# A change to a kernel

A Trainium2 kernel in raw Bass. Each change is traced through the code before it is run; then its result is given, and at the end why.

## The inputs

From the reference program:

~~~python
D_MODEL = 1024
BATCH = 1
SEQ = 128
DEPTH = 2
DEC_BATCH = 1
DEC_SEQ = 512
PAST_LEN = 128
GRID_W = 64
N_SSM_LAYERS = (DEPTH + 1) // 2
N_ATTN_LAYERS = DEPTH // 2
EPS = 1e-6
F_FLOOR = 1e-30
SSD_D_INNER = D_MODEL
SSD_HEAD_DIM = 64
SSD_HEADS = SSD_D_INNER // SSD_HEAD_DIM
SSD_GROUPS = 2
SSD_HPG = SSD_HEADS // SSD_GROUPS
SSD_STATE = 128
SSD_XBC = SSD_D_INNER + 2 * SSD_GROUPS * SSD_STATE
SSD_CONV = 3
SSD_CHUNK = 128
HG_D = D_MODEL
HG_HEAD_DIM = 128
HG_HEADS = HG_D // HG_HEAD_DIM
HG_CHUNK = 32
SSM_IN = SSD_D_INNER + SSD_XBC + 2 * SSD_HEADS + 5 * HG_D
ATTN_HEADS = 16
ATTN_KV_HEADS = 4
ATTN_GROUP = ATTN_HEADS // ATTN_KV_HEADS
ATTN_HEAD_DIM = D_MODEL // ATTN_HEADS
ATTN_IN = (ATTN_HEADS + 2 * ATTN_KV_HEADS) * ATTN_HEAD_DIM
ATTN_BLOCK = 128
ROPE_THETA = 10000.0
FFN_DIM = 2816
FFN_CONV = 3
kernel_name = 'hybrid_ssd_hgrn2_gqa_diffusion_step'
~~~

## The kernel

This version passes the check below. Parts that the changes do not touch are left out, as marked.

~~~python
from contextlib import ExitStack
import numpy as np
import concourse.bass as bass
from concourse import mybir
F32 = mybir.dt.float32
F32R = mybir.dt.float32r
U8 = mybir.dt.uint8
ALU = mybir.AluOpType
ACT = mybir.ActivationFunctionType
AX_X = mybir.AxisListType.X
P = 128
D_MODEL = 1024
# ... lines 13 to 18 stand in the diff
EPS = 1e-6
F_FLOOR = 1e-30
HEADS_SSD, SSD_P, SSD_GROUPS = 16, 64, 2
HPG = HEADS_SSD // SSD_GROUPS
HG_HEADS, HG_SET = 8, 4
LEVELS = 7
ATTN_HEADS, KV_HEADS, HD = 16, 4, 64
FFN_T = 2816 // P
FFN_H = FFN_T // 2
RING = 4
ADA_RING = 2
N_ADA = 2 * 6 * KT
ADA_FIRST = 2 * KT
CP = NT + 1
UP = NT + 3
# ... lines 34 to 36 left out
SMALL = {}
# ... lines 38 to 42 left out
IDENT, ONES, GT, LT, LE, GE, BD64, ROT = range(8)
# ... lines 44 to 47 left out
        tiles.append((kind, i, [(slot, k, k) for k in range(KT)]))
# ... lines 49 to 51 left out
        for half in range(2):
# ... lines 53 to 57 left out
                tiles.append(("down", (layer, half, m), t))
# ... lines 59 to 75 left out
    for half in (1, 0):
# ... lines 77 to 90 left out
LAST_TILE = {}
for _t, (_k, _i, _kts) in enumerate(TILES):
    for _s, _, _ in _kts:
        LAST_TILE[_s] = _t
MID_SLOTS = [_s for _s in range(N_SLOTS) if TILES[LAST_TILE[_s]][2][-1][0] != _s]
MID_COUNT = {_s: _n + 1 for _n, _s in enumerate(MID_SLOTS)}
FIRST_OF = {}
# ... lines 98 to 104 left out
NORMS = [8] + [1] * 8 + [8] + [8, 8, 8, 8] + [1] * 12 + [8, 8, 8]
N_ADALN0, N_HG, N_SSD, N_RES0, N_FFN0, N_RES1, N_ATT, N_QK, N_RES2, N_FFN1, N_RES3 = 0, 1, 9, 10, 11, 12, 13, 14, 26, 27, 28
NORM_BASE = [sum(NORMS[:i]) for i in range(len(NORMS) + 1)]
# ... lines 108 to 110 left out
ATT_UNITS = [(h, b) for h in range(ATTN_HEADS) for b in range(TT)]
def hybrid_step(nc, x, cond_small, consts, masks8, rope, s_ssd, s_hg, cache_k, cache_v, wstream, wada,
                y_out, k_out, v_out, ssd_out, hg_out):
    yssd_dram = nc.dram_tensor("yssd_scratch", [P, KT * NT], F32).ap()
    with ExitStack() as ctx:
        def sb(name, shape, dt=F32, stack=ctx):
            return stack.enter_context(nc.sbuf_tensor(name, shape, dt))
        def sem(name):
            return ctx.enter_context(nc.semaphore(name))
        ring = sb("ring", [P, RING, KT, P])
        adaring = sb("adaring", [P, ADA_RING, KT, P])
        whi = sb("whi", [P, 2, KT, P], F32R)
        wlo = sb("wlo", [P, 2, KT, P], F32R)
        hh = sb("hh", [P, KT, NT], F32R)
        hl = sb("hl", [P, KT, NT], F32R)
        ybuf = sb("ybuf", [P, KT, NT])
        sq = sb("sq", [P, 2, NT + 2])
        rt = sb("rt", [P, NT])
        rb = sb("rb", [P, NT])
        wk = sb("wk", [P, 4, NT + 4])
        cm = sb("cm", [P, 8, P])
# ... lines 132 to 134 left out
        condT = sb("condT", [P, KT, 2])
        scal = sb("scal", [P, 6, KT, 2])
        lbt = sb("lbt", [P, 4, 2 * KT])
        def par(name, a=None, b=None):
            lo, hi = SMALL[name]
            return small[:, lo:hi] if a is None else small[:, lo + a:lo + (a + 1 if b is None else b)]
        with ExitStack() as ph:
# ... lines 142 to 154 left out
            dtw = sb("dtw", [P, 3, TT, 32], F32, ph)
            eal = sb("eal", [P, 32], F32, ph)
            dect = sb("dect", [P, 4, TT, HPG], F32, ph)
            wdec = sb("wdec", [P, 2, TT, HPG], F32, ph)
        with ExitStack() as ph:
            qs = sb("qs", [P, HG_SET, NT], F32, ph)
            fg = sb("fg", [P, 2, HG_SET, NT], F32, ph)
            kg = sb("kg", [P, 2, HG_SET, NT], F32, ph)
            vtok = sb("vtok", [P, TT, HG_SET * P], F32, ph)
# ... lines 164 to 168 left out
        ktok = wk[:, 2:4, 0:HG_SET * P].rearrange("p d (h t) -> p d h t", h=HG_SET)
        mask_in = ybuf[:, 0:2].rearrange("p f t -> p (f t)")[:, 0:2 * LEVELS * 64 + P]
# ... lines 171 to 191 stand in the diff
            return pg[:, a % 2, 768:770]
        small_in = sem("small_in")
        x_in = sem("x_in")
        x_again = sem("x_again")
        w_loaded = [sem(f"w_loaded{i}") for i in range(RING)]
        ada_loaded = [sem(f"ada_loaded{i}") for i in range(ADA_RING)]
        whi_ready = sem("whi_ready")
        wlo_ready = sem("wlo_ready")
        part_used = sem("part_used")
        tile_ready = sem("tile_ready")
        tile_free = [sem(f"tile_free{i}") for i in range(2)]
        cond_ready = sem("cond_ready")
        ada_ready = sem("ada_ready")
# ... lines 205 to 210 stand in the diff
        aff_ready = sem("aff_ready")
        h_ready = sem("h_ready")
# ... lines 213 to 215 left out
        g_ready = sem("g_ready")
        dt_abs = sem("dt_abs")
        dt_log = sem("dt_log")
        dt_ready = sem("dt_ready")
# ... lines 220 to 242 left out
        lb_e = sem("lb_e")
# ... lines 244 to 264 left out
        mx_ready = sem("mx_ready")
        pe_exp = sem("pe_exp")
        pr_ready = sem("pr_ready")
        pt_ready = sem("pt_ready")
# ... lines 269 to 291 left out
            return mod[:, i, c:c + 1]
        @block.sync
# ... lines 294 to 306 stand in the diff
                    sp.wait_ge(wlo_ready, s - RING + 1)
                sp.dma_start(ring[:, s % RING], wstream[s]).then_inc(w_loaded[s % RING], 16)
# ... lines 309 to 317 left out
                    load_ada(a)
                    at += 1
# ... lines 320 to 367 stand in the diff
                else:
                    last.then_inc(tile_ready, 1)
# ... lines 370 to 397 stand in the diff
                        o = (2 * d + n) * TT * HPG
                        last = nc.tensor.matmul(ps[:, 2, o:o + TT * HPG].rearrange("p (t h) -> p t h", t=TT),
# ... lines 400 to 504 left out
            def ffn(layer):
                for half in range(2):
                    t0 = FIRST_OF[("gate", (layer, half * FFN_H))]
                    for i in range(2 * FFN_H):
                        gemm(t0 + i, h_base=H_BASE["ffn0" if layer == 0 else "ffn1"] if not half and not i else None)
# ... lines 510 to 531 stand in the diff
                t += 1
                if h == 0:
# ... lines 534 to 550 left out
            for i in range(14 + 2):
# ... lines 552 to 555 left out
                if 2 <= i <= 13:
                    j = i - 2
                    pe.wait_ge(qk_norm, j + 1)
                    if j:
                        pe.wait_ge(rope_done, j)
# ... lines 561 to 566 stand in the diff
            pe.wait_ge(tr_done, 16)
            for b in range(2):
                pe.wait_ge(tile_free[b], freed(b, FIRST_OF["aout"]))
# ... lines 570 to 582 left out
            def att_out(u):
                h, b = ATT_UNITS[u]
                kv, r = h // (ATTN_HEADS // KV_HEADS), HD * (h % 2)
                vt = keys(b)[1]
                pe.wait_ge(pr_ready, u + 1)
                if u:
# ... lines 589 to 595 stand in the diff
                h, b = ATT_UNITS[u]
                kv, r = h // (ATTN_HEADS // KV_HEADS), HD * (h % 2)
                vt = keys(b)[1]
                pe.wait_ge(pt_done, u + 1)
                if u >= 2:
                    pe.wait_ge(ao_done, u - 1)
                for j, v in enumerate(vt):
                    last = nc.tensor.matmul(ps[r:r + HD, 2 + u % 2, 0:P], av[:, v, kv * HD:(kv + 1) * HD],
# ... lines 604 to 616 stand in the diff
                    pe.wait_ge(pe_exp, nu)
                gemm(t + m, h_base=H_BASE["ao"] if m == 0 else None)
# ... lines 619 to 623 left out
        def _(act):
            chain = [0]
            prepped = [0]
            def link(ins):
                chain[0] += 1
                ins.then_inc(ach, 1)
                act.wait_ge(ach, chain[0])
            def prep(t):
                upto = min(TILES[t][2][-1][0] + 2, N_SLOTS)
                for s in range(prepped[0], upto):
                    act.wait_ge(w_loaded[s % RING], 16 * (s // RING + 1))
                    if s >= 2:
                        if s - 2 in MID_COUNT:
                            act.wait_ge(part_used, MID_COUNT[s - 2])
                        else:
                            act.wait_ge(tile_ready, LAST_TILE[s - 2] + 1)
                    nc.scalar.copy(whi[:, s % 2], ring[:, s % RING]).then_inc(whi_ready, 1)
                prepped[0] = max(prepped[0], upto)
            def squares(n, src, waits):
                for i in range(NORMS[n]):
# ... lines 644 to 656 stand in the diff
                    n = k * KT + ft
                    act.wait_ge(t_ready, n + 1)
                    if ft >= 2:
                        act.wait_ge(h_ready, base + ft - 1)
                    for lo, hi, c in SEQS:
                        last = nc.scalar.activation(wk[:, 2 + ft % 2, lo:hi], wk[:, ft % 2, lo:hi], ACT.Identity,
                                                    scale=scal[:, 0, ft, c:c + 1],
                                                    bias=mod_at(layer, 3 * which, ft, c))
                    last.then_inc(aff_ready, 1)
            def arrived(t):
                act.wait_ge(tile_ready, t + 1)
                a = ada_after(t)
                if a is not None:
                    nc.scalar.activation(mod[:, a, :], pada(a), ACT.Identity, bias=par("ada_b", a))
            def conv_in(t, n):
# ... lines 672 to 682 stand in the diff
            def ssd(g):
# ... lines 684 to 686 left out
                for i in range(4):
                    if i == 0:
                        act.wait_ge(conv_done, 6 * (g + 1))
                    last = nc.scalar.activation(ybuf[:, 4 * g + i], xsT[:, i], ACT.Copy,
                                                scale=par("ssd_d", 4 * g + i))
# ... lines 692 to 729 left out
            def ffn(layer):
                n0 = 12 + layer * 4 * FFN_H
                for half in range(2):
                    t0 = FIRST_OF[("gate", (layer, half * FFN_H))]
                    for i in range(2 * FFN_H):
# ... lines 735 to 737 left out
                        if i % 2 == 0:
                            act.wait_ge(conv_ready, n + 1)
                            gi = (2 * layer + half) * FFN_H + i // 2
                            if gi:
                                act.wait_ge(g_ready, gi)
                            nc.scalar.activation(sq[:, 0, 0:CP], wk[:, 2 + n % 2, 0:CP], ACT.Silu).then_inc(conv_done, 1)
                    for m in range(KT):
                        t = t0 + 2 * FFN_H + m
                        prep(t)
                        if half == 0:
                            evac(t, ybuf[:, m])
            nt = lambda t: (tile_free[t % 2], t // 2 + 1)
            act.wait_ge(small_in, 48)
            nc.scalar.activation(condT[:].rearrange("p k c -> p (k c)"), par("cond"), ACT.Silu).then_inc(cond_ready, 1)
            nc.scalar.activation(eal[:], par("a_log"), ACT.Exp).then_inc(lb_e, 1)
            act.wait_ge(lb_d, 1)
            nc.scalar.activation(lbt[:, 1], lbt[:, 0], ACT.Exp).then_inc(lb_e, 1)
            squares(N_ADALN0, lambda i: xT[:, i], lambda i: act.wait_ge(x_in, 16) if i == 0 else None)
            root(N_ADALN0, D_MODEL)
            affine(0, 0, 0, 0)
            t = n = 0
# ... lines 759 to 764 stand in the diff
                    t += 1
                for i in range(6):
                    prep(t)
                    conv_in(t, n)
                    act.wait_ge(conv_ready, n + 1)
                    dst = bcT[:, i] if i < 2 else xsT[:, i - 2]
# ... lines 771 to 784 left out
            for g in range(2):
# ... lines 786 to 794 left out
                for d in range(2):
# ... lines 796 to 811 stand in the diff
            for h in range(KT):
                prep(t)
# ... lines 814 to 844 left out
            for i in range(14):
                t = t0 + i
                prep(t)
                if i < 12:
                    dst = aq[:, i] if i < 8 else ak[:, i - 8, 0:NT]
# ... lines 850 to 860 stand in the diff
            act.wait_ge(tr_ready, 16)
            nc.scalar.copy(tr_evac_k[1], ps[:, 1, :].rearrange("p (k t) -> p k t", k=KV_HEADS)[:, :, 0:HD]).then_inc(tr_done, 1)
            prep(FIRST_OF["aout"] - 1)
            nu = len(ATT_UNITS)
# ... lines 865 to 874 stand in the diff
                if u >= 2:
# ... lines 876 to 886 stand in the diff
            x_squares(N_FFN1, 2)
# ... lines 888 to 890 left out
            for ft in range(KT):
                act.wait_ge(x_ready, 3 * KT + ft + 1)
                act.dma_start(y_out[:, ft], xT[:, ft]).then_inc(y_written, 16)
            act.wait_ge(y_written, 16 * KT)
        @block.vector
        def _(dve):
# ... lines 897 to 899 left out
            def link(ins):
                chain[0] += 1
                ins.then_inc(vch, 1)
                dve.wait_ge(vch, chain[0])
            def prep(t):
                upto = min(TILES[t][2][-1][0] + 2, N_SLOTS)
                for s in range(prepped[0], upto):
                    dve.wait_ge(whi_ready, s + 1)
                    V.tensor_tensor(wlo[:, s % 2], ring[:, s % RING], whi[:, s % 2].bitcast(F32),
                                    ALU.subtract).then_inc(wlo_ready, 1)
                prepped[0] = max(prepped[0], upto)
            def arrived(t):
                dve.wait_ge(tile_ready, t + 1)
                a = ada_after(t)
                if a is not None:
                    V.tensor_scalar(mod[:, a, :], pada(a), par("ada_b", a), None, ALU.add)
# ... lines 916 to 943 left out
            def residual(k, layer, which, n):
# ... lines 945 to 948 left out
                link(V.tensor_tensor(scal[:, 1], mod[:, i:i + KT, :], g, ALU.mult))
                recip(n)
# ... lines 951 to 957 stand in the diff
                                                      op0=ALU.mult, op1=ALU.add)
# ... lines 959 to 963 left out
            def conv(t, n, w, b):
# ... lines 965 to 968 left out
                ins = V.scalar_tensor_tensor(out=c, in0=u[:, 2:CP + 2], scalar=w[2], in1=c, op0=ALU.mult, op1=ALU.add)
# ... lines 970 to 1086 left out
            def ffn(layer):
# ... lines 1088 to 1092 left out
                for half in range(2):
                    t0 = FIRST_OF[("gate", (layer, half * FFN_H))]
                    for i in range(2 * FFN_H):
# ... lines 1096 to 1099 left out
                        if i % 2:
                            gi = i // 2
                            gn = (2 * layer + half) * FFN_H + gi
                            dve.wait_ge(conv_ready, n + 1)
# ... lines 1104 to 1119 stand in the diff
            V.tensor_tensor(lbt[:, 0], par("lb"), par("lb"), ALU.subtract).then_inc(lb_d, 1)
            dve.wait_ge(lb_e, 2)
            link(V.reciprocal(lbt[:, 2], lbt[:, 1]))
            link(V.tensor_tensor(lbt[:, 3], lbt[:, 1], lbt[:, 2], ALU.mult))
            link(V.tensor_tensor(lbt[:, 0], lbt[:, 3], lbt[:, 3], ALU.subtract))
            link(V.tensor_scalar(lbt[:, 1], lbt[:, 0], -1.0, 1.0, ALU.mult, ALU.add))
            for a in range(ADA_FIRST):
                ada(a)
            adaln(0, 0, 0, 0, N_ADALN0)
            pads()
            t = n = 0
# ... lines 1131 to 1141 stand in the diff
                    link(V.scalar_tensor_tensor(out=dtt[:], in0=dtw[:, 0], scalar=0.0, in1=dtw[:, 1],
                                                op0=ALU.max, op1=ALU.add))
                    V.scalar_tensor_tensor(out=adt[:], in0=dtt[:], scalar=-1.0,
                                           in1=eal[:].unsqueeze(1).broadcast_to([P, TT, 32]),
                                           op0=ALU.mult, op1=ALU.mult).then_inc(dt_ready, 1)
                    dve.wait_ge(dt_ready, 1)
# ... lines 1148 to 1166 left out
            for g in range(2):
# ... lines 1168 to 1170 left out
                for d in range(2):
                    for i in range(4):
# ... lines 1173 to 1178 left out
                        V.tensor_scalar(kg[:, d, i], kg[:, d, i], lbt[:, 1, c:c + 1], None,
                                        ALU.mult).then_inc(fk_ready, 1)
                        t += 1
                for i in range(4):
# ... lines 1183 to 1188 stand in the diff
                recip(N_HG + h)
                dve.wait_ge(tile_free[t % 2], t // 2 + 1)
                link(V.tensor_tensor(ybuf[:, h], ybuf[:, h], rb[:], ALU.mult))
                V.scalar_tensor_tensor(out=ybuf[:, h], in0=ybuf[:, h], scalar=par("hg_g", h), in1=wk[:, h % 2, 0:NT],
                                       op0=ALU.mult, op1=ALU.mult).then_inc(og_done, 1)
                t += 1
            dve.wait_ge(tile_ready, t)
# ... lines 1196 to 1207 left out
            for m in range(KT):
                prep(t)
                arrived(t)
# ... lines 1211 to 1217 stand in the diff
            residual(0, 0, 0, N_RES0)
            adaln(1, 0, 1, H_BASE["ffn0"], N_FFN0)
            ffn(0)
            for b in range(2):
                dve.wait_ge(tile_free[b], freed(b, FIRST_OF["aq"]))
# ... lines 1223 to 1245 left out
            prep(FIRST_OF["aout"] - 1)
            nu = len(ATT_UNITS)
# ... lines 1248 to 1260 stand in the diff
                r = HD * (h % 2)
# ... lines 1262 to 1274 stand in the diff
            for m in range(KT):
                t = FIRST_OF["aout"] + m
                prep(t)
# ... lines 1278 to 1284 stand in the diff
            residual(2, 1, 0, N_RES2)
            adaln(3, 1, 1, H_BASE["ffn1"], N_FFN1)
            ffn(1)
            for b in range(2):
                dve.wait_ge(tile_free[b], freed(b, len(TILES)))
            residual(3, 1, 1, N_RES3)
# ... lines 1291 to 1296 stand in the diff
                else:
                    pool.wait_ge(h_ready, KT)
                for d in range(2):
                    G.dma_start(st[:, d, 0 if d == 0 else 3], s_ssd[:, d, 512 * g:512 * (g + 1)]).then_inc(s0_in, 16)
# ... lines 1301 to 1314 left out
            for g in range(2):
# ... lines 1316 to 1319 left out
                for p, pair in enumerate(HG_PAIRS):
                    np_ = g * len(HG_PAIRS) + p
                    for i in range(LEVELS):
                        w = 1 << i
                        for d in range(2):
                            n = (np_ * LEVELS + i) * 2 + d
                            tok = slice(pair[d] * P, (pair[d] + 1) * P)
# ... lines 1327 to 1332 left out
                    if p == 0:
                        pool.wait_ge(hs_done, 8 * g + 2)
                        for d in range(2):
                            G.dma_start(hg_out[:, d, g * HG_SET:(g + 1) * HG_SET], hfin[:, d]).then_inc(hfin_out, 16)
            pool.wait_ge(o_done[0], 10)
            pool.wait_ge(o_done[1], 10)
            pool.wait_ge(hs_done, 16)
            pool.wait_ge(kk_ready, 4 * LEVELS * len(HG_PAIRS))
# ... lines 1341 to 1348 stand in the diff
            G.dma_start(av[:, TT].rearrange("p (k n) -> p k n", k=KV_HEADS), cache_v).then_inc(kv_in, 16)
            G.dma_start(cs[:, 0], rope[:, 0]).then_inc(kv_in, 16)
            G.dma_start(cs[:, 1], rope[:, 1]).then_inc(kv_in, 16)
            pool.wait_ge(tr_done, 16)
            G.dma_start(k_out, kout[:]).then_inc(kv_out, 16)
# ... lines 1354 to 1361 stand in the diff
    base = np_ * (4 + 2 * LEVELS)
    return base + 4 if i == 0 else base + 4 + 2 * (i - 1) + d + 1
def constant_arrays():
# ... lines 1365 to 1372 left out
    cm = np.stack([a.astype(np.float32) for a in mats] + [rot], axis=1)
# ... lines 1374 to 1386 left out
    tok = np.arange(SAMPLE)
    pos = np.stack([tok // 64, tok % 64]).astype(np.float32)
# ... lines 1389 to 1401 left out
    cm, m8, rope = constant_arrays()
# ... lines 1403 to 1420 left out
        if kind in ("conv", "z", "q", "v", "og"):
# ... lines 1422 to 1426 left out
        if kind in ("gate", "val"):
# ... lines 1428 to 1437 left out
    for kind, i, kts in TILES:
# ... lines 1439 to 1444 left out
    wada = np.concatenate([wtiles(v["ada_w"][0]), wtiles(v["ada_w"][1])])
# ... lines 1446 to 1477 left out
~~~

## The check

Each version is built for the chip and then run in the instruction-level simulator with its race detector on. The run must end, and the outputs must be finite and agree with the reference within bounds. A version can fail by a data race, a semaphore race, a deadlock, NaN or inf, wrong values, a read of memory that it has not written, or a refusal by the build. The simulator fills memory that was never written with NaN and refuses most reads of bytes that still belong to an earlier tile.

## Change 1, to the kernel above

~~~diff
--- before.py
+++ after.py
@@ -13,6 +13,7 @@
 KT = D_MODEL // P
 SAMPLE, PROMPT = 512, 128
 NT = SAMPLE + PROMPT
+HALF = NT // 2
 SEQS = ((0, SAMPLE, 1), (SAMPLE, NT, 0))
 TT = NT // P
 PROMPT_TT = TT - 1
@@ -171,21 +172,27 @@
         sfin, xw = sq[:, 0, 0:512], sq[:, 1, 0:512]
         xT = sb("xT", [P, KT, NT])
         with ExitStack() as ph:
-            gh = sb("gh", [P, FFN_H, NT + 2], F32R, ph)
-            gl = sb("gl", [P, FFN_H, NT + 2], F32R, ph)
+            adabig = sb("adabig", [P, ADA_FIRST - ADA_RING, KT, P], F32, ph)
+        with ExitStack() as ph:
+            gh = sb("gh", [P, FFN_H, NT], F32R, ph)
+            gl = sb("gl", [P, FFN_H, NT], F32R, ph)
         with ExitStack() as ph:
             aq = sb("aq", [P, 8, NT], F32, ph)
             ak = sb("ak", [P, KV_HEADS, NT + P], F32, ph)
             av = sb("av", [P, TT + 1, KV_HEADS * HD], F32, ph)
-            pr = sb("pr", [P, 2, NT], F32, ph)
+            pr = sb("pr", [P, 3, NT], F32, ph)
             pt = sb("pt", [P, 2, TT, P], F32, ph)
             cs = sb("cs", [P, 2, SAMPLE], F32, ph)
             ck = sb("ck", [P, KV_HEADS, 2, HD], F32, ph)
             kout = sb("kout", [P, KV_HEADS, HD], F32, ph)
-            mxs = sb("mxs", [P, 2, 4], F32, ph)
+            mxs = sb("mxs", [P, 4, 4], F32, ph)
         pg = ctx.enter_context(nc.psum_tensor("pg", [P, 2, 1024], F32))
         ps = ctx.enter_context(nc.psum_tensor("ps", [P, 4, 512], F32))
-        pn = ps[:, 2:4, :].rearrange("p a b -> p (a b)")[:, 0:NT]
+        pn = ps[:, 2:4, 0:HALF]
+        def tile_of(t):
+            return pg[:, t % 2].rearrange("p (h t) -> p h t", h=2)[:, :, 0:HALF]
+        def two(a):
+            return a.rearrange("p (h t) -> p h t", h=2)
         def pada(a):
             if a < ADA_FIRST:
                 return pg[:, a // 2 % 2, a % 2 * 512:a % 2 * 512 + 2]
@@ -205,6 +212,11 @@
         mod_ready = sem("mod_ready")
         sq_ready = sem("sq_ready")
         nsum_ready = sem("nsum_ready")
+        ac_ready = sem("ac_ready")
+        yn_ready = sem("yn_ready")
+        vt_ready = sem("vt_ready")
+        vt_done = sem("vt_done")
+        adabig_loaded = [sem(f"adabig_loaded{i}") for i in range(ADA_FIRST - ADA_RING)]
         rt_ready = sem("rt_ready")
         r_ready = sem("r_ready")
         t_ready = sem("t_ready")
@@ -294,13 +306,16 @@
         def _(sp):
             sp.dma_start(small[:], cond_small).then_inc(small_in, 16)
             sp.dma_start(cm[:], consts).then_inc(small_in, 16)
+            sp.dma_start(xT[:], x).then_inc(x_in, 16)
             sp.dma_start(mask_in, masks8).then_inc(small_in, 16)
-            sp.dma_start(xT[:], x).then_inc(x_in, 16)
             def load_ada(a):
+                if ADA_RING <= a < ADA_FIRST:
+                    sp.dma_start(adabig[:, a - ADA_RING], wada[a]).then_inc(adabig_loaded[a - ADA_RING], 16)
+                    return
                 if a >= ADA_FIRST + ADA_RING:
                     sp.wait_ge(tile_ready, a - ADA_FIRST - ADA_RING + 1)
-                elif a >= ADA_RING:
-                    sp.wait_ge(ada_ready, a - ADA_RING + 1)
+                elif a >= ADA_FIRST:
+                    sp.wait_ge(ada_ready, a - ADA_FIRST + 1)
                 sp.dma_start(adaring[:, a % ADA_RING], wada[a]).then_inc(ada_loaded[a % ADA_RING], 16)
             def load_w(s):
                 if s >= RING:
@@ -320,48 +335,41 @@
         @block.tensor
         def _(pe):
             def ada(a):
-                pe.wait_ge(ada_loaded[a % ADA_RING], 16 * (a // ADA_RING + 1))
+                if ADA_RING <= a < ADA_FIRST:
+                    pe.wait_ge(adabig_loaded[a - ADA_RING], 16)
+                    w = adabig[:, a - ADA_RING]
+                else:
+                    turn = 0 if a < ADA_RING else (a - ADA_FIRST) // ADA_RING + 1
+                    pe.wait_ge(ada_loaded[a % ADA_RING], 16 * (turn + 1))
+                    w = adaring[:, a % ADA_RING]
                 if 4 <= a < ADA_FIRST:
                     pe.wait_ge(mod_ready, a - 3)
                 for k in range(KT):
-                    last = nc.tensor.matmul(pada(a), adaring[:, a % ADA_RING, k, :], condT[:, k, :],
+                    last = nc.tensor.matmul(pada(a), w[:, k, :], condT[:, k, :],
                                             start=k == 0, stop=k == KT - 1)
                 last.then_inc(ada_ready if a < ADA_FIRST else tile_ready, 1)
             def gemm(t, h_base=None, g_base=None):
                 kind, _, kts = TILES[t]
-                out = pg[:, t % 2, 0:NT]
+                out = tile_of(t)
                 if t >= 2:
                     pe.wait_ge(tile_free[t % 2], t // 2)
                 hi, lo = (gh, gl) if kind == "down" else (hh, hl)
-                if kind in ("dt", "v", "av"):
-                    pe.wait_ge(wlo_ready, kts[0][0] + 1)
+                seen = -1
+                for n, (s, pos, k) in enumerate(kts):
+                    if s > seen:
+                        pe.wait_ge(wlo_ready, s + 1)
+                        seen = s
                     if h_base is not None:
-                        pe.wait_ge(h_ready, h_base + KT)
-                    s = kts[0][0] % 2
-                    for tt in range(TT):
-                        tok = slice(tt * P, (tt + 1) * P)
-                        for k in range(KT):
-                            for n, (a, w) in enumerate(((hi, whi), (lo, whi), (hi, wlo))):
-                                last = nc.tensor.matmul(out[:, tok], a[:, k, tok], w[:, s, k, :],
-                                                        start=k == 0 and n == 0, stop=k == KT - 1 and n == 2)
-                else:
-                    seen = -1
-                    for n, (s, pos, k) in enumerate(kts):
-                        if s > seen:
-                            pe.wait_ge(wlo_ready, s + 1)
-                            seen = s
-                        if h_base is not None:
-                            pe.wait_ge(h_ready, h_base + k + 1)
-                        if g_base is not None:
-                            pe.wait_ge(g_ready, g_base + k + 1)
-                        for m, (a, w) in enumerate(((hi, whi), (lo, whi), (hi, wlo))):
-                            for lo_t, hi_t, _ in SEQS:
-                                gap = 1 if kind == "down" and lo_t else 0
-                                last = nc.tensor.matmul(out[:, lo_t:hi_t], w[:, s % 2, pos, :],
-                                                        a[:, k, lo_t + gap:hi_t + gap],
-                                                        start=n == 0 and m == 0, stop=n == len(kts) - 1 and m == 2)
-                        if s in MID_COUNT and LAST_TILE[s] == t and kts[n + 1][0] != s:
-                            last.then_inc(part_used, 1)
+                        pe.wait_ge(h_ready, h_base + k + 1)
+                    if g_base is not None:
+                        pe.wait_ge(g_ready, g_base + k + 1)
+                    for m, (a, w) in enumerate(((hi, whi), (lo, whi), (hi, wlo))):
+                        for half in range(2):
+                            last = nc.tensor.matmul(out[:, half], w[:, s % 2, pos, :],
+                                                    a[:, k, half * HALF:(half + 1) * HALF],
+                                                    start=n == 0 and m == 0, stop=n == len(kts) - 1 and m == 2)
+                    if s in MID_COUNT and LAST_TILE[s] == t and kts[n + 1][0] != s:
+                        last.then_inc(part_used, 1)
                 a = ada_after(t)
                 if a is not None:
                     ada(a)
@@ -370,28 +378,40 @@
             def norm(n, which=ONES):
                 if n >= 1:
                     pe.wait_ge(rt_ready, n)
-                for i in range(NORMS[n]):
-                    c = NORM_BASE[n] + i
-                    pe.wait_ge(sq_ready, c + 1)
-                    for lo_t, hi_t, _ in SEQS:
-                        last = nc.tensor.matmul(pn[:, lo_t:hi_t], cm[:, which, :], sq[:, c % 2, lo_t:hi_t],
-                                                start=i == 0, stop=i == NORMS[n] - 1)
-                    last.then_inc(nsum_ready, 1)
+                if NORMS[n] > 1:
+                    pe.wait_ge(ac_ready, ac_count(NORM_BASE[n + 1]))
+                    src = rt
+                else:
+                    pe.wait_ge(sq_ready, NORM_BASE[n] + 1)
+                    src = sq[:, NORM_BASE[n] % 2]
+                for half in range(2):
+                    last = nc.tensor.matmul(pn[:, half], cm[:, which, :], src[:, half * HALF:(half + 1) * HALF],
+                                            start=True, stop=True)
+                last.then_inc(nsum_ready, 1)
             def transposes(j, jobs):
                 if j >= 2:
                     pe.wait_ge(tr_done, j - 1)
                 for i, src in enumerate(jobs):
                     last = nc.tensor.transpose(ps[:, j % 2, i * P:(i + 1) * P], src, cm[:, IDENT, :])
                 last.then_inc(tr_ready, 1)
+            def turn(n, t, src):
+                pe.wait_ge(tile_free[t % 2], t // 2 + 1)
+                if n:
+                    pe.wait_ge(vt_done, n)
+                bank = ps[:, 0:2].rearrange("p a b -> p (a b)")
+                for tt in range(TT):
+                    last = nc.tensor.transpose(bank[:, tt * P:(tt + 1) * P], src[:, tt * P:(tt + 1) * P],
+                                               cm[:, IDENT, :])
+                last.then_inc(vt_ready, 1)
             def ssd(g):
                 pe.wait_ge(conv_done, 6 * (g + 1))
+                pe.wait_ge(dt_ready, 1)
                 j = 7 * g
                 tok = lambda t: slice(t * P, (t + 1) * P)
                 transposes(j, [bcT[:, 0, tok(t)] for t in range(4)])
                 transposes(j + 1, [bcT[:, 0, tok(4)]])
                 for t in range(TT):
                     transposes(j + 2 + t, [xsT[:, i, tok(t)] for i in range(4)])
-                pe.wait_ge(dt_ready, 1)
                 for d in range(2):
                     a = adt[:, :, d * 16 + HPG * g:d * 16 + HPG * (g + 1)]
                     for n, m in enumerate(((GT, LT)[d], ONES)):
@@ -510,22 +530,28 @@
                     for m in range(KT):
                         gemm(t0 + 2 * FFN_H + m, g_base=(2 * layer + half) * FFN_H if m == 0 else None)
             pe.wait_ge(small_in, 48)
+            norm(N_ADALN0)
             pe.wait_ge(cond_ready, 1)
             for a in range(ADA_FIRST):
                 ada(a)
-            norm(N_ADALN0)
             t = 0
             for g in range(SSD_GROUPS):
                 for _ in range(11 if g == 0 else 10):
                     gemm(t, h_base=0 if t == 0 else None)
+                    if t == 1:
+                        turn(0, 0, sq[:, 0])
                     t += 1
                 ssd(g)
             pe.wait_ge(att_zero, 1)
             pe.wait_ge(yu_done, 2 * len(SSD_UNITS))
             for g in range(2):
-                for _ in range(16):
+                for i in range(16):
                     gemm(t)
+                    if i > 12:
+                        turn(4 * g + i - 12, t - 1, wk[:, (i - 13) % 2])
                     t += 1
+                turn(4 * g + 4, t - 1, wk[:, 1])
+                pe.wait_ge(vt_done, 4 * g + 5)
                 hgrn(g)
             for h in range(KT):
                 gemm(t)
@@ -561,6 +587,9 @@
                     src = aq[:, j, 0:SAMPLE] if j < 8 else ak[:, j - 8, 0:SAMPLE]
                     nc.tensor.matmul(ps[:, 1, :], cm[:, ROT, :], src, start=True, stop=True).then_inc(rot_ready, 1)
             pe.wait_ge(rope_done, 12)
+            for i in range(2):
+                turn(9 + i, FIRST_OF["av"] + i, wk[:, 2 + i])
+            pe.wait_ge(vt_done, 11)
             pe.wait_ge(kv_in, 16 * 5)
             transposes(14, [ck[:, kv].rearrange("p a b -> p (a b)") for kv in range(KV_HEADS)])
             transposes(15, [ak[:, kv, SAMPLE:NT] for kv in range(KV_HEADS)])
@@ -589,7 +618,7 @@
                     pe.wait_ge(pt_done, u)
                 bank = ps[:, 0:2, :].rearrange("p a b -> p (a b)")
                 for j in range(len(vt)):
-                    last = nc.tensor.transpose(bank[:, j * P:(j + 1) * P], pr[:, u % 2, j * P:(j + 1) * P],
+                    last = nc.tensor.transpose(bank[:, j * P:(j + 1) * P], pr[:, u % 3, j * P:(j + 1) * P],
                                                cm[:, IDENT, :])
                 last.then_inc(pt_ready, 1)
             def att_pv(u):
@@ -604,13 +633,13 @@
                                             pt[:, u % 2, j, :], start=j == 0, stop=j == len(vt) - 1)
                 last.then_inc(ao_ready, 1)
             nu = len(ATT_UNITS)
-            for u in range(nu + 2):
+            for u in range(nu + 3):
                 if u < nu:
                     att_scores(u)
-                if 1 <= u <= nu:
-                    att_out(u - 1)
-                if u >= 2:
-                    att_pv(u - 2)
+                if 2 <= u < nu + 2:
+                    att_out(u - 2)
+                if u >= 3:
+                    att_pv(u - 3)
             t = FIRST_OF["aout"]
             for m in range(KT):
                 if m < 2:
@@ -644,13 +673,17 @@
                     c = NORM_BASE[n] + i
                     waits(i)
                     if c >= 2:
-                        act.wait_ge(nsum_ready, c - 1)
+                        m = max(m for m in range(len(NORMS)) if NORM_BASE[m] <= c - 2)
+                        if NORMS[m] > 1:
+                            act.wait_ge(ac_ready, ac_count(c - 1))
+                        else:
+                            act.wait_ge(nsum_ready, m + 1)
                     nc.scalar.activation(sq[:, c % 2, 0:NT], src(i), ACT.Square).then_inc(sq_ready, 1)
             def root(n, width):
-                act.wait_ge(nsum_ready, NORM_BASE[n + 1])
+                act.wait_ge(nsum_ready, n + 1)
                 if n:
                     act.wait_ge(r_ready, n)
-                nc.scalar.activation(rt[:], pn, ACT.Sqrt, scale=1.0 / width, bias=EPS).then_inc(rt_ready, 1)
+                nc.scalar.activation(two(rt[:]), pn, ACT.Sqrt, scale=1.0 / width, bias=EPS).then_inc(rt_ready, 1)
             def affine(k, layer, which, base):
                 modulated(act, (layer * 6 + 3 * which + 2) * KT)
                 for ft in range(KT):
@@ -672,11 +705,17 @@
                 if n >= 2:
                     act.wait_ge(conv_ready, n - 1)
                 arrived(t)
-                nc.scalar.copy(wk[:, n % 2, 1:SAMPLE + 1], pg[:, t % 2, 0:SAMPLE])
-                nc.scalar.copy(wk[:, n % 2, SAMPLE + 2:UP - 1], pg[:, t % 2, SAMPLE:NT]).then_inc(tile_free[t % 2], 1)
+                a, b = tile_of(t)[:, 0], tile_of(t)[:, 1]
+                nc.scalar.copy(wk[:, n % 2, 1:HALF + 1], a)
+                nc.scalar.copy(wk[:, n % 2, HALF + 1:SAMPLE + 1], b[:, 0:SAMPLE - HALF])
+                nc.scalar.copy(wk[:, n % 2, SAMPLE + 2:UP - 1], b[:, SAMPLE - HALF:]).then_inc(tile_free[t % 2], 1)
             def evac(t, dst, func=ACT.Copy, scale=1.0):
                 arrived(t)
-                nc.scalar.activation(dst, pg[:, t % 2, 0:NT], func, scale=scale).then_inc(tile_free[t % 2], 1)
+                nc.scalar.activation(two(dst), tile_of(t), func, scale=scale).then_inc(tile_free[t % 2], 1)
+            def turned(n, dst):
+                act.wait_ge(vt_ready, n + 1)
+                bank = ps[:, 0:2].rearrange("p a b -> p (a b)")[:, 0:NT]
+                nc.scalar.copy(dst, bank.rearrange("p (t n) -> p t n", t=TT)).then_inc(vt_done, 1)
             def tr_evac(j, dst, n):
                 act.wait_ge(tr_ready, j + 1)
                 nc.scalar.copy(dst, ps[:, j % 2, 0:n]).then_inc(tr_done, 1)
@@ -759,6 +798,8 @@
             for g in range(SSD_GROUPS):
                 if g == 0:
                     prep(t)
+                    evac(t, sq[:, 0, 0:NT])
+                    prep(t + 1)
                     act.wait_ge(dt_abs, 1)
                     link(nc.scalar.activation(dtw[:, 2], dtw[:, 1], ACT.Exp, scale=-1.0))
                     nc.scalar.activation(dtw[:, 1], dtw[:, 2], ACT.Ln, bias=1.0).then_inc(dt_log, 1)
@@ -796,16 +837,19 @@
                     for i in range(4):
                         prep(t)
                         arrived(t)
-                        nc.scalar.activation(fg[:, d, i], pg[:, t % 2, 0:NT], ACT.Sigmoid)
-                        nc.scalar.activation(kg[:, d, i], pg[:, t % 2, 0:NT], ACT.Sigmoid,
+                        nc.scalar.activation(two(fg[:, d, i]), tile_of(t), ACT.Sigmoid)
+                        nc.scalar.activation(two(kg[:, d, i]), tile_of(t), ACT.Sigmoid,
                                              scale=-1.0).then_inc(tile_free[t % 2], 1)
                         t += 1
                 for i in range(4):
                     prep(t)
-                    arrived(t)
-                    nc.scalar.copy(vtok[:, :, i * P:(i + 1) * P],
-                                   pg[:, t % 2, 0:NT].rearrange("p (t n) -> p t n", t=TT)).then_inc(tile_free[t % 2], 1)
+                    if i >= 2:
+                        act.wait_ge(vt_ready, 4 * g + i)
+                    evac(t, wk[:, i % 2, 0:NT])
+                    if i:
+                        turned(4 * g + i, vtok[:, :, (i - 1) * P:i * P])
                     t += 1
+                turned(4 * g + 4, vtok[:, :, 3 * P:4 * P])
                 hgrn(g)
             act.wait_ge(o_done[0], 10)
             act.wait_ge(o_done[1], 10)
@@ -850,11 +894,11 @@
                     evac(t, dst)
                     squares(N_QK + i, lambda _, dst=dst: dst, lambda _, t=t: act.wait_ge(*nt(t)))
                 else:
-                    act.wait_ge(tile_ready, t + 1)
-                    nc.scalar.copy(av[:, 0:TT, (i - 12) * P:(i - 11) * P],
-                                   pg[:, t % 2, 0:NT].rearrange("p (t n) -> p t n", t=TT)).then_inc(tile_free[t % 2], 1)
+                    evac(t, wk[:, 2 + i - 12, 0:NT])
                 if 1 <= i <= 12:
                     root(N_QK + i - 1, HD)
+            for i in range(2):
+                turned(9 + i, av[:, 0:TT, i * P:(i + 1) * P])
             tr_evac_k = (ak[:, :, NT:NT + P], kout[:])
             act.wait_ge(tr_ready, 15)
             nc.scalar.copy(tr_evac_k[0], ps[:, 0, :].rearrange("p (k t) -> p k t", k=KV_HEADS)).then_inc(tr_done, 1)
@@ -865,10 +909,10 @@
             def att_exp(u):
                 n = P if ATT_UNITS[u][1] == PROMPT_TT else NT
                 act.wait_ge(mx_ready, u + 1)
-                if u >= 2:
-                    act.wait_ge(pt_ready, u - 1)
-                nc.scalar.activation(pr[:, u % 2, 0:n], pg[:, u % 2, 0:n], ACT.Exp, scale=HD ** -0.5,
-                                     bias=mxs[:, u % 2, 1:2], accum_out=mxs[:, u % 2, 2:3]).then_inc(pe_exp, 1)
+                if u >= 3:
+                    act.wait_ge(pt_ready, u - 2)
+                nc.scalar.activation(pr[:, u % 3, 0:n], pg[:, u % 2, 0:n], ACT.Exp, scale=HD ** -0.5,
+                                     bias=mxs[:, u % 4, 1:2], accum_out=mxs[:, u % 4, 2:3]).then_inc(pe_exp, 1)
             def att_pt(u):
                 n = P if ATT_UNITS[u][1] == PROMPT_TT else NT
                 act.wait_ge(pt_ready, u + 1)
@@ -876,11 +920,11 @@
                     act.wait_ge(ao_ready, u - 1)
                 nc.scalar.copy(pt[:, u % 2].rearrange("p t n -> p (t n)")[:, 0:n],
                                ps[:, 0:2, :].rearrange("p a b -> p (a b)")[:, 0:n]).then_inc(pt_done, 1)
-            for u in range(nu + 1):
+            for u in range(nu + 2):
+                if u >= 2:
+                    att_pt(u - 2)
                 if u < nu:
                     att_exp(u)
-                if u >= 1:
-                    att_pt(u - 1)
             for m in range(KT):
                 prep(FIRST_OF["aout"] + m)
             y_squares(N_RES2, FIRST_OF["aout"])
@@ -951,7 +995,7 @@
                 if k == 0:
                     dve.wait_ge(x_again, 16)
                 for ft in range(KT):
-                    link(V.tensor_tensor(ybuf[:, ft], ybuf[:, ft], rb[:], ALU.mult))
+                    dve.wait_ge(yn_ready, k * KT + ft + 1)
                     for lo, hi, c in SEQS:
                         last = V.scalar_tensor_tensor(out=xT[:, ft, lo:hi], in0=ybuf[:, ft, lo:hi],
                                                       scalar=scal[:, 1, ft, c:c + 1], in1=xT[:, ft, lo:hi],
@@ -1104,16 +1148,20 @@
                             dve.wait_ge(conv_done, 12 + gn + 1)
                             if half and gi == 0:
                                 dve.wait_ge(tile_ready, t0)
-                            link(V.tensor_tensor(sq[:, 1, 0:CP], wk[:, 2 + n % 2, 0:CP], sq[:, 0, 0:CP], ALU.mult))
-                            link(V.tensor_copy(gh[:, gi, 0:CP], sq[:, 1, 0:CP]))
-                            V.tensor_tensor(gl[:, gi, 0:CP], sq[:, 1, 0:CP], gh[:, gi, 0:CP].bitcast(F32),
+                            for lo, hi, c in SEQS:
+                                o = 1 - c
+                                last = V.tensor_tensor(sq[:, 1, lo:hi], wk[:, 2 + n % 2, lo + o:hi + o],
+                                                       sq[:, 0, lo + o:hi + o], ALU.mult)
+                            link(last)
+                            link(V.tensor_copy(gh[:, gi], sq[:, 1, 0:NT]))
+                            V.tensor_tensor(gl[:, gi], sq[:, 1, 0:NT], gh[:, gi].bitcast(F32),
                                             ALU.subtract).then_inc(g_ready, 1)
                     for m in range(KT):
                         t = t0 + 2 * FFN_H + m
                         prep(t)
                         if half:
                             arrived(t)
-                            V.tensor_tensor(ybuf[:, m], ybuf[:, m], pg[:, t % 2, 0:NT],
+                            V.tensor_tensor(two(ybuf[:, m]), two(ybuf[:, m]), tile_of(t),
                                             ALU.add).then_inc(tile_free[t % 2], 1)
             dve.wait_ge(small_in, 48)
             link(V.tensor_copy(m8[:], mask_in))
@@ -1131,11 +1179,12 @@
             for g in range(SSD_GROUPS):
                 if g == 0:
                     prep(t)
-                    arrived(t)
-                    raw = pg[:, 0, 0:NT].rearrange("p (t n) -> p t n", t=TT)[:, :, 0:32]
-                    V.tensor_tensor(dtw[:, 0], raw, par("dt_b").unsqueeze(1).broadcast_to([P, TT, 32]),
-                                    ALU.add).then_inc(tile_free[0], 1)
-                    dve.wait_ge(tile_free[0], 1)
+                    prep(t + 1)
+                    dve.wait_ge(vt_ready, 1)
+                    raw = ps[:, 0:2].rearrange("p a b -> p (a b)")[:, 0:NT].rearrange("p (t n) -> p t n", t=TT)
+                    V.tensor_tensor(dtw[:, 0], raw[:, :, 0:32], par("dt_b").unsqueeze(1).broadcast_to([P, TT, 32]),
+                                    ALU.add).then_inc(vt_done, 1)
+                    dve.wait_ge(vt_done, 1)
                     V.scalar_tensor_tensor(out=dtw[:, 1], in0=dtw[:, 0], scalar=-1.0, in1=dtw[:, 0],
                                            op0=ALU.mult, op1=ALU.max).then_inc(dt_abs, 1)
                     dve.wait_ge(dt_log, 1)
@@ -1183,6 +1232,7 @@
                     prep(t)
                     t += 1
                 dve.wait_ge(fk_ready, 8 * (g + 1))
+                dve.wait_ge(vt_ready, 4 * g + 5)
                 hgrn(g)
             for h in range(KT):
                 prep(t)
@@ -1211,7 +1261,7 @@
                 if m == 0:
                     for b in range(2):
                         dve.wait_ge(tile_free[b], freed(b, t))
-                V.tensor_tensor(ybuf[:, m], ybuf[:, m], pg[:, t % 2, 0:NT], ALU.add).then_inc(tile_free[t % 2], 1)
+                V.tensor_tensor(two(ybuf[:, m]), two(ybuf[:, m]), tile_of(t), ALU.add).then_inc(tile_free[t % 2], 1)
                 t += 1
             for b in range(2):
                 dve.wait_ge(tile_free[b], freed(b, t))
@@ -1248,13 +1298,13 @@
             def att_max(u):
                 n = P if ATT_UNITS[u][1] == PROMPT_TT else NT
                 dve.wait_ge(sc_ready, u + 1)
-                link(V.reduce_max(mxs[:, u % 2, 0:1], pg[:, u % 2, 0:n], AX_X))
-                V.tensor_scalar(mxs[:, u % 2, 1:2], mxs[:, u % 2, 0:1], -HD ** -0.5, None, ALU.mult).then_inc(mx_ready, 1)
+                link(V.reduce_max(mxs[:, u % 4, 0:1], pg[:, u % 2, 0:n], AX_X))
+                V.tensor_scalar(mxs[:, u % 4, 1:2], mxs[:, u % 4, 0:1], -HD ** -0.5, None, ALU.mult).then_inc(mx_ready, 1)
             def att_prob(u):
                 n = P if ATT_UNITS[u][1] == PROMPT_TT else NT
                 dve.wait_ge(pe_exp, u + 1)
-                link(V.reciprocal(mxs[:, u % 2, 3:4], mxs[:, u % 2, 2:3]))
-                V.tensor_scalar(pr[:, u % 2, 0:n], pr[:, u % 2, 0:n], mxs[:, u % 2, 3:4], None,
+                link(V.reciprocal(mxs[:, u % 4, 3:4], mxs[:, u % 4, 2:3]))
+                V.tensor_scalar(pr[:, u % 3, 0:n], pr[:, u % 3, 0:n], mxs[:, u % 4, 3:4], None,
                                 ALU.mult).then_inc(pr_ready, 1)
             def att_evac(u):
                 h, b = ATT_UNITS[u]
@@ -1262,13 +1312,13 @@
                 dve.wait_ge(ao_ready, u + 1)
                 V.tensor_copy(ybuf[r:r + HD, h // 2, b * P:(b + 1) * P],
                               ps[r:r + HD, 2 + u % 2, 0:P]).then_inc(ao_done, 1)
-            for u in range(nu + 3):
+            for u in range(nu + 4):
+                if 1 <= u <= nu:
+                    att_prob(u - 1)
                 if u < nu:
                     att_max(u)
-                if 1 <= u <= nu:
-                    att_prob(u - 1)
-                if u >= 3:
-                    att_evac(u - 3)
+                if u >= 4:
+                    att_evac(u - 4)
             dve.wait_ge(ao_done, nu)
             for f in range(KT):
                 split((hh[:, f], hl[:, f]), ybuf[:, f], H_BASE["ao"] + f)
@@ -1278,7 +1328,7 @@
                 dve.wait_ge(tile_ready, t + 1)
                 if m == 0:
                     dve.wait_ge(h_ready, H_BASE["ao"] + KT)
-                V.tensor_copy(ybuf[:, m], pg[:, t % 2, 0:NT]).then_inc(tile_free[t % 2], 1)
+                V.tensor_copy(two(ybuf[:, m]), tile_of(t)).then_inc(tile_free[t % 2], 1)
             t = FIRST_OF["aout"] + KT
             for b in range(2):
                 dve.wait_ge(tile_free[b], freed(b, t))
@@ -1291,6 +1341,23 @@
         @block.gpsimd
         def _(pool):
             G = nc.gpsimd
+            def add_squares(n):
+                if n:
+                    pool.wait_ge(r_ready, n)
+                for i in range(NORMS[n]):
+                    c = NORM_BASE[n] + i
+                    k = ac_count(c)
+                    pool.wait_ge(sq_ready, c + 1)
+                    if i == 0:
+                        G.tensor_copy(rt[:], sq[:, c % 2, 0:NT]).then_inc(ac_ready, 1)
+                    else:
+                        pool.wait_ge(ac_ready, k)
+                        G.tensor_tensor(rt[:], rt[:], sq[:, c % 2, 0:NT], ALU.add).then_inc(ac_ready, 1)
+            def normalise(n):
+                pool.wait_ge(r_ready, n + 1)
+                for ft in range(KT):
+                    G.tensor_tensor(ybuf[:, ft], ybuf[:, ft], rb[:], ALU.mult).then_inc(yn_ready, 1)
+            add_squares(N_ADALN0)
             for g in range(SSD_GROUPS):
                 if g:
                     pool.wait_ge(yu_done, len(SSD_UNITS))
@@ -1341,8 +1408,13 @@
             pool.wait_ge(hfin_out, 64)
             pool.wait_ge(yssd_out, 32)
             G.dma_start(xT[:].rearrange("p f t -> p (f t)"), yssd_dram).then_inc(yssd_in, 16)
+            add_squares(N_SSD)
             pool.wait_ge(h_ready, H_BASE["ssd"] + KT)
             G.dma_start(xT[:], x).then_inc(x_again, 16)
+            for a, b in ((N_RES0, N_FFN0), (N_RES1, N_ATT)):
+                add_squares(a)
+                normalise(a)
+                add_squares(b)
             pool.wait_ge(tile_ready, FIRST_OF["aq"])
             for a in range(2):
                 G.dma_start(ck[:, :, a], cache_k).then_inc(kv_in, 16)
@@ -1354,8 +1426,15 @@
             for b in range(2):
                 pool.wait_ge(tile_free[b], freed(b, FIRST_OF["aout"]))
             G.dma_start(v_out, av[:, PROMPT_TT].rearrange("p (k n) -> p k n", k=KV_HEADS)).then_inc(kv_out, 16)
+            add_squares(N_RES2)
+            normalise(N_RES2)
+            add_squares(N_FFN1)
+            add_squares(N_RES3)
+            normalise(N_RES3)
             pool.wait_ge(kv_out, 32)
 H_BASE = {"adaln0": 0, "hg": 8, "ssd": 16, "ffn0": 24, "att": 32, "ao": 40, "ffn1": 48}
+def ac_count(c):
+    return sum(min(max(c - NORM_BASE[m], 0), 8) for m in range(len(NORMS)) if NORMS[m] > 1)
 def freed(b, t):
     return (t + 1 - b) // 2
 def qp_need(np_, i, d):
~~~

### Trace

1. The hunks, in order.
- HALF = 320 is added.
- `adabig` [P,14,KT,P] overlays the gh/gl and attention phases. gh/gl shrink to NT columns, `pr` goes to 3 slots, `mxs` to 4. `pn`, `tile_of` and `two` split 640 tokens as 320 + 320 over two PSUM banks.
- New semaphores: ac_ready, yn_ready, vt_ready, vt_done, adabig_loaded.
- SP: the x load moves earlier; weights 2..15 go to adabig without a wait.
- PE: `ada` picks a buffer, `gemm` has one path, `norm` reads a sum in `rt`, and `turn` transposes through ps banks 0 and 1.
- PE main program: the first norm moves up; turns are added for dt, v and av; attention is deepened by one unit.
- ACT: squares/root counts, `conv_in`, `evac`, `turned`, attention order.
- DVE: residual waits yn_ready; gated product without the gap column; dt read from ps; attention order.
- Pool: `add_squares` and `normalise`.

2. Space. The attention phase is now 20480 + 12288 + 6144 + 7680 + 5120 + 4096 + 2048 + 1024 + 64 = 58944 B. The old largest phase there was gh + gl = 2 x 11 x 642 x 4 = 56496 B. Growth is 2448 B. Printed tensors outside it: ring 16384, adaring 8192, whi and wlo 16384, hh, hl and ybuf 61440, sq 5136, rt and rb 5120, wk 10304, cm 4096, xT 20480, together 147536. With the phase that is 206480 of about 212,800. Some small tensors are left out, so the total cannot be formed fully; about 6,300 B remain for all the small ones.

3. Does adabig overlay live data? The SSD and HGRN phases close before xT is allocated, so xT takes their first 20480 B and adabig the next 57344 B. `eal` belongs to the SSD phase and is written early by `nc.scalar.activation(eal[:], par("a_log"), ACT.Exp)`, with nothing ordering it against the adabig loads. If its offset is below 77824, that is a race. The tensors ahead of it in that phase are left out, so its offset is unknown. Open, possible only.

4. First norm. ACT squares c = 0..7 into sq[c % 2]; for c >= 2 it waits `ac_count(c - 1)` = c - 1, so Pool has consumed square c - 2. Pool copies, then adds, waiting its own ac_ready k, so rt's read-after-write is covered. PE waits ac_ready 8 and writes 320 columns into each of banks 2 and 3. Root waits nsum_ready 1. Later sums wait `r_ready, n`, which covers the previous reader of rt. For a norm of one square, `nsum_ready, m + 1` matches one increment per norm. PE doing the norm ahead of `ada` causes no cycle: ACT reaches the squares after lb_d, which DVE gives before its ada loop.

5. Weights for ada. a = 0,1 use ring turn 0; a = 16,17 use turn 1, wait 32 on ada_loaded; a = 18 uses turn 2. The loader for 16 waits ada_ready 1 and for 17 waits 2, the counts of the matmuls that last read those slots. Closed.

6. Does every write into pg still miss the tile? `tile_of(t)` is `pg[:, t % 2].rearrange("p (h t) -> p h t", h=2)[:, :, 0:HALF]`. With 1024 columns per half of pg, that is columns 0..319 and 512..831. Before, a tile was columns 0..639. The late modulation output is the unchanged `return pg[:, a % 2, 768:770]`. Since 512 <= 768 < 832, columns 768 and 769 are now token 320 + 256 = 576 and token 577.

7. When is that written? `gemm` ends its matmuls and then runs `a = ada_after(t)`, `if a is not None: ada(a)`. The body of ada_after is left out, but the loader's `pe`-side count `tile_ready, a - ADA_FIRST - ADA_RING + 1` says that slot a - 2 is finished by tile a - 2 - 16, so a = 16 + t. ADA_FIRST is even, so a % 2 = t % 2: the same half of pg. For t = 0, a = 16: after the tile is complete, `nc.tensor.matmul(pada(a), w[:, k, :], condT[:, k, :], start=k == 0, ...)` overwrites columns 768 and 769 of pg[:, 0]. k = 0 has start set, so by the Trainium skill (PSUM page) it overwrites those data rather than adding. k = 1..7 accumulate the modulation product there.
Only `last.then_inc(tile_ready ...)` of the ada releases the reader, so every reader sees the clobbered pair. For a middle tile, t = 40 (a = 56), the same; the last is t = 79, a = 95. A parity other than this would hit the neighbouring tile instead, so no choice saves it.

8. Does anything use these tokens? SEQS makes 512..639 the prompt sequence; token 576 is prompt token 64. `evac` copies `tile_of(t)` whole; `conv_in` copies `b[:, SAMPLE - HALF:]`, that is columns 192..319 of the second half, including 256 and 257. The conv, z, q, f, v and FFN tiles among the first 80 therefore carry two wrong tokens on all channels. These feed the prompt's states, attention keys and y_out. The values are finite. One queue makes both writes, and tile_ready orders the readers after them, so this clobber needs no race. Fault found.

9. Turns. Turn 0 waits tile_free[0] >= 1, given by evac(0) into sq[:,0]; DVE reads ps after vt_ready 1. SSD transposes follow dt_ready, which follows vt_done 1. For v with g = 0: turns 1..4; evac i = 2 waits vt_ready 2, so turn 1 has read wk[0]. ACT at i = 1 preps and evacuates the tile of PE's i = 13 before `turned`, so PE's turn 1 after that gemm is reachable. No cycle.

10. av. tile_free no longer says that av is written, yet Pool's v_out first waits tr_done 16. PE waits vt_done 11 before transposes(14), and ACT's tr_done follows from that, so av is ordered. Whether rope still uses wk[2:4] at the av evacuation is left out.

11. Attention. PE step u: scores(u), out(u-2), pv(u-3). out(2), at step 4, needs prob(2) from DVE step 3 and pt(1) from ACT step 3. ACT step 4: pt(2) needs out(2), exp(4) needs max(4). DVE step 4: prob(3) needs exp(3) from ACT step 3, max(4) needs scores(4), evac(0) needs pv(0) from PE step 3. All earlier or ahead in the queue. exp(3) reuses pr[0] after pt_ready 1, so out(0) has read it. The tail with nu + 3 and nu + 4 covers unit 79. Closed.

12. Residual. Pool's normalise order RES0, RES1, RES2, RES3 gives yn_ready 8, 16, 24, 32, matching `k * KT + ft + 1`; DVE waits all of them before rb is rewritten.

13. Weighing. The clobber of columns 768 and 769 holds on every schedule and begins with tile 0. The eal overlap would be a race met earlier, but rests on unseen sizes. The build and waits otherwise look sound. The forecast is finite wrong values for prompt tokens 64 and 65 and all that depends on them.

Verdict before the run: it gives wrong values (chance of passing: 5 in 100).

### Result

The version failed with a data race.

~~~text
RaceCondition: Single-core race (core 0)
WRITE(eal) without proper synchronization with prior op WRITE(adabig) that updates adabig_loaded13 to 16, but this WRITE only waited on adabig_loaded13 >= 0. The prior op is SDMA packets on HWDGE queue of SP (qSPDynamicHW) engines 0,1,2,3,4,5,6,7,8,9,10,11,12,13,14,15 (#19 on engine 0).
Prior Instruction I-71 :  SP DMACopy out=[dt.float32@adabig_set+13312:[[14336, 128], [1, 1024]]] in=[dt.float32@in_wada_set+1966080:[[1024, 128], [1, 1024]]] queue=qSPDynamicHW mode=Copy oob_is_err=True cce_op=AluOpType.bypass single_packet=False ant_dge_precooked=True  update:S[adabig_loaded13]+=16
Current Instruction I-16652 : ACT Activation out=[dt.float32@eal_set:[[32, 128], [1, 32]]] in=[dt.float32@small_set+650:[[682, 128], [1, 32]], 0, 1, 0] func=ActivationFunctionType.Exp  update:S[lb_e]++1
~~~

## Trying a fix

Step 3 left this open: `adabig_set+13312` is slot 13, whose load ends at `adabig_loaded13` 16, and ACT's early Exp writes `eal` there. The write must follow PE's reading of it, without holding back `lb_e`. Steps 6 and 7's columns 768:770 need moving too.

~~~diff
--- before.py
+++ after.py
@@ -197,5 +197,5 @@
             if a < ADA_FIRST:
                 return pg[:, a // 2 % 2, a % 2 * 512:a % 2 * 512 + 2]
-            return pg[:, a % 2, 768:770]
+            return pg[:, a % 2, 832:834]
         small_in = sem("small_in")
         x_in = sem("x_in")
@@ -789,5 +789,4 @@
             act.wait_ge(small_in, 48)
             nc.scalar.activation(condT[:].rearrange("p k c -> p (k c)"), par("cond"), ACT.Silu).then_inc(cond_ready, 1)
-            nc.scalar.activation(eal[:], par("a_log"), ACT.Exp).then_inc(lb_e, 1)
             act.wait_ge(lb_d, 1)
             nc.scalar.activation(lbt[:, 1], lbt[:, 0], ACT.Exp).then_inc(lb_e, 1)
@@ -802,4 +801,5 @@
                     prep(t + 1)
                     act.wait_ge(dt_abs, 1)
+                    link(nc.scalar.activation(eal[:], par("a_log"), ACT.Exp))
                     link(nc.scalar.activation(dtw[:, 2], dtw[:, 1], ACT.Exp, scale=-1.0))
                     nc.scalar.activation(dtw[:, 1], dtw[:, 2], ACT.Ln, bias=1.0).then_inc(dt_log, 1)
@@ -1167,5 +1167,5 @@
             link(V.tensor_copy(m8[:], mask_in))
             V.tensor_tensor(lbt[:, 0], par("lb"), par("lb"), ALU.subtract).then_inc(lb_d, 1)
-            dve.wait_ge(lb_e, 2)
+            dve.wait_ge(lb_e, 1)
             link(V.reciprocal(lbt[:, 2], lbt[:, 1]))
             link(V.tensor_tensor(lbt[:, 3], lbt[:, 1], lbt[:, 2], ALU.mult))
~~~

Tile 0 follows all sixteen early products on PE, and ACT waits for that tile before the moved Exp; `dt_log` then orders DVE's read of `eal`. One `lb_e` increment remains, so DVE waits for 1. Columns 832 and 833 lie past the tile, in the same bank. No space is added. A left-out wait on `lb_e`, or a rope use of `wk[:, 2:4]` beside the av evacuation, could still fail. Chance of passing: 62 in 100.

The patched version passed the check.

The run confirms the two repairs together: no race is reported and the values agree (not run on a chip). It does not prove the move of columns 768:770 alone. The patch cures the race: the write of `eal` now comes after PE's use of the slot. It gives up that activation's early place, and `link` adds a wait on ACT that the order against `adabig` does not need. The rest of the change stays.

## Why change 1 failed

The deciding rule: a write over a DMA's destination has to be ordered before that DMA starts or after it has completed, which its full semaphore shows; here it also has to follow the matmuls that read the loaded weights. The detector's message shows the missing wait; the Trainium skill (DMA page) agrees that only the full 16 means the data has landed.

Before the change, no load shown starting without a wait reached these bytes. A chip could be harmed: a late load leaves weights in `eal`; an earlier load has up to 32 weights per partition overwritten before PE uses them, since PE's first norm, ahead of `ada`, waits for ACT squares queued after that Exp (not run).

The trace in hindsight. Step 3 found the exact pair but stopped at "Open, possible only", and step 13 ranked it below the clobber, so its forecast of finite wrong values named the wrong failure. The offset could be bracketed. The earlier kernel passed with `xT` loaded at the start and `eal` written unordered, so `eal` could not lie in `xT`'s 20480 B, the first of the phase's bytes. From above, step 2's tensors without `xT` (127056 B), with `small` (682 x 4 = 2728 B, a size printed only in the message), `condT`, `scal` and `lbt` (704 B), leave at most 82504 B for the phase; `dect` and `wdec` follow `eal` with 960 B, so `eal`, itself 128 B, starts at 81416 or lower. Only about 3.6 KB above 77824 was free of `adabig`; overlap was far the likeliest case, and it is met first.

Steps 6 and 7 name a second fault: columns 768 and 769 inside `tile_of`. The patched version does not have it; `832:834` lies outside 0..319 and 512..831. Its wrong values were not run alone, and the body of `ada_after` is left out, so which tile each product falls in is inferred.

To carry over. When a new early-loaded buffer is laid over a closed phase's bytes, check that every early write to that phase's tensors is ordered, directly or through another engine, after the load and the last use of its data, or that the written data is finished with before the load starts, and bracket an unprinted offset by what the passing kernel already loads without waits and by the space left.
